# A change to a kernel

A Trainium2 kernel in raw Bass. Each change is traced through the code before it is run; then its result is given, and at the end why.

## The inputs

From the reference program:

~~~python
D_MODEL = 1024
BATCH = 1
SEQ = 512
DEPTH = 2
CHUNK = 64
N_META = 16
N_A_LAYERS = DEPTH // 2
N_B_LAYERS = DEPTH - N_A_LAYERS
D_RNN = 3 * D_MODEL // 2
N_LRU_BLOCKS = 16
LRU_BLOCK = D_RNN // N_LRU_BLOCKS
LRU_C = 8.0
CONV_A_WIDTH = 4
N_FOX_HEADS = 16
FOX_HEAD_DIM = D_MODEL // N_FOX_HEADS
Q_BLOCK = 128
D_FF = ((8 * D_MODEL // 3 + 255) // 256) * 256
CONV_F_WIDTH = 3
DN_ALPHA = (2 * DEPTH) ** 0.25
DN_BETA = (8 * DEPTH) ** -0.25
LN_EPS = 1e-5
HEAD_DIM = 64
NORM_EPS = 1e-6
D_FF_2 = 2752
A_HEADS = 6
A_WIDTH = 384
A_DECAY_LORA = 32
A_AAA_LORA = 32
A_GATE_LORA = 64
A_MV_LORA = 16
A_GN_EPS = 64e-5
A_SLAB = (384, 384, 384, 32, 32, 64)
A_IN = 1280
B_HEADS = 6
B_WIDTH = 384
B_KV_LATENT = 128
B_IDX_HEADS = 8
B_IDX_DIM = 64
B_TOPK_MAX = 256
B_QUERY_BLOCK = 128
B_SLAB = (384, 128, 512, 64, 8)
B_IN = 1096
C_HEADS = 4
C_WIDTH = 256
C_CHUNK = 128
C_ROPE_BASE = 10000.0
C_SLAB = (256, 256, 256, 256)
C_IN = 1024
D_MIX = 1024
N_IN = 3400
def setup_inputs(seed=0):
    out = dict(first_inputs(seed))
    for name, value in second_inputs(seed + 1).items():
        if name != "x":
            out[name + "_2"] = value
    return out
def setup_inputs(seed=0):
    import zlib
    import numpy as np
    out = dict(_drawn_inputs(seed))
    spreads = {}
    factors = {'a_b_r': 8.0,
     'a_b_i': 8.0,
     'f_conv_b': 3.07,
     'ffn1_norm_2': 3.091,
     'rwkv_w2_2': 2.676,
     'rwkv_a0_2': 2.773,
     'rwkv_k_k_2': 7.607,
     'rwkv_k_a_2': 4.726,
     'rwkv_ln_w_2': 5.591,
     'rwkv_ln_b_2': 8.0,
     'rwkv_vres_mu_2': 11.649,
     'rwkv_v0_2': 17.129,
     'dsa_kv_norm_2': 8.0,
     'ffn2_norm_2': 4.489,
     'final_norm_2': 7.888}
    for name, (base, spread) in spreads.items():
        noise = np.random.default_rng([zlib.crc32(name.encode()), seed]).standard_normal(out[name].shape)
        drawn = base * np.exp(spread * noise) if base else spread * noise
        out[name] = __import__('jax').numpy.asarray(drawn.astype(out[name].dtype))
    for name, factor in factors.items():
        out[name] = (out[name] * factor).astype(out[name].dtype)
    return out
~~~

## The kernel

This version passes the check below. Parts that the changes do not touch are left out, as marked.

~~~python
import concourse.bass as bass
from concourse import mybir
from contextlib import ExitStack, contextmanager
import math
import numpy as np
FP32 = mybir.dt.float32
FP32R = mybir.dt.float32r
ALU = mybir.AluOpType
ACT = mybir.ActivationFunctionType
AX = mybir.AxisListType
P = 128
D = 1024
KT = D // P
SEQ = 512
META = 16
T1 = SEQ + META
# ... lines 17 to 28 left out
HEADS1 = 16
HD = 64
QB = 128
NEG = -1.0e30
# ... lines 33 to 38 left out
    def psum(self, ps, bank, row=0, rows=P):
# ... lines 40 to 60 left out
def vector_columns():
    cols, at = {}, 0
    def add(name, n):
        nonlocal at
        cols[name] = (at, n)
# ... lines 66 to 101 left out
        self.ps = ctx.enter_context(nc.psum_tensor("psum", [P, 8, 512], FP32))
# ... lines 103 to 109 left out
        at, _ = COLS[name]
# ... lines 111 to 119 left out
def lru_stage(nc, m, d, following):
    a = m.lru
    G, U = N_RNN // 3, 2 * N_RNN
    HALF = S1.width
# ... lines 124 to 126 left out
    pairs = [(0, 0), (1, 0), (0, 1), (1, 1), (2, 1), (1, 2), (2, 2)]
    pads = [a.pads[:, j, :] for j in range(3)]
# ... lines 129 to 133 left out
    with stage(nc, "lru", "loaded0", "loaded1", "loaded2", "loaded3", "mix_loaded", "preloaded", "x_hi", "x_lo", "w_hi", *tokens, "vec_loaded", "const",
# ... lines 135 to 177 left out
        def _(pe):
            def unit(u):
# ... lines 180 to 182 left out
                for h in range(2):
                    cols = slice(h * HALF, (h + 1) * HALF)
# ... lines 185 to 192 left out
            def mix(g):
                pe.wait_ge(s["mix_lo"], g + 1)
                pe.wait_ge(s["c_lo"], 3 * g + 3)
                for j in range(3):
                    uses = [n for n, (k, to) in enumerate(pairs) if to == j]
                    for gate, (out, psum) in enumerate((("r_out", "r_psum"), ("i_out", "i_psum"))):
                        if 3 * g + j:
                            pe.wait_ge(s[out], 3 * g + j)
                        for h in range(2):
                            for n in uses:
                                w = slice((7 * gate + n) * P, (7 * gate + n + 1) * P)
                                t, cols = 3 * g + pairs[n][0], slice(h * HALF, (h + 1) * HALF)
# ... lines 205 to 220 left out
        def _(act):
            def split_hi(u):
                act.wait_ge(s[f"loaded{u % 4}"], 16 * (u // 4) + 16)
                if u >= 3:
                    act.wait_ge(s["unit_done"], u - 2)
                nc.scalar.copy(m.ws.hi[:, u % 3, :], m.raw[:, u % 4, :]).then_inc(s["w_hi"], 1)
# ... lines 227 to 232 left out
            def open_gate(g, j):
                u = first_gate(g) + j
                act.wait_ge(s["unit_done"], u + 1)
                if g:
                    act.wait_ge(s["product"], 3 * (g - 1) + j + 1)
                nc.scalar.activation(S1.sbuf(opened[j]), S1.psum(m.ps, 2 * (u % 2)), ACT.Gelu_apprx_tanh).then_inc(
                    s["emptied"], 1)
            def gates(g, j):
# ... lines 241 to 244 left out
                nc.scalar.activation(S1.sbuf(rr[j]), S1.psum(m.ps, 4), ACT.Tanh, bias=half_r[:, t:t + 1],
                                     scale=0.5).then_inc(s["r_out"], 1)
                act.wait_ge(s["i_psum"], t + 1)
                nc.scalar.activation(S1.sbuf(ii[j]), S1.psum(m.ps, 6), ACT.Tanh, bias=half_i[:, t:t + 1],
                                     scale=0.5).then_inc(s["i_out"], 1)
# ... lines 250 to 308 left out
        def _(dve):
            own = Own(dve, s["vec_own"])
            def split_lo(u):
                dve.wait_ge(s["w_hi"], u + 1)
                nc.vector.tensor_tensor(m.ws.lo[:, u % 3, :], m.raw[:, u % 4, :], m.ws.hi[:, u % 3, :].bitcast(FP32),
                                        ALU.subtract).then_inc(s["w_lo"], 1)
# ... lines 315 to 336 left out
            def gated(g, j):
                t, c = 3 * g + j, conv(g, j)
                dve.wait_ge(s["i_out"], t + 1)
                own.then(nc.vector.scalar_tensor_tensor(ii[j], ii[j], 1.0, c, ALU.add, ALU.mult))
                own.wait()
                dve.wait_ge(s["exp_ready"], t + 1)
                own.then(nc.vector.scalar_tensor_tensor(ii[j], rr[j], 1.0, ii[j], ALU.add, ALU.mult))
# ... lines 344 to 425 left out
        self.hi, self.lo = hi, lo
class Rms:
# ... lines 428 to 430 left out
    def split_hi(self, act, k):
        self.nc.scalar.activation(self.m.xs.hi[:, k, :], self.x(k), ACT.Copy, scale=self.m.col(self.gain, k)).then_inc(
            self.s["x_hi"], 1)
    def split_lo(self, dve, k):
        dve.wait_ge(self.s["x_hi"], KT * self.p + k + 1)
        self.nc.vector.scalar_tensor_tensor(self.m.xs.lo[:, k, :], self.x(k), self.m.col(self.gain, k),
                                            self.m.xs.hi[:, k, :].bitcast(FP32), ALU.mult, ALU.subtract).then_inc(
            self.s["x_lo"], 1)
# ... lines 439 to 453 left out
    def root(self, act):
        act.wait_ge(self.s["sq_psum"], self.p + 1)
        self.nc.scalar.activation(self.m.rstd, self.m.ps[:, 7, :], ACT.Sqrt, scale=1.0 / D,
                                  bias=self.m.eps[:, 1:2]).then_inc(self.s["std_ready"], 1)
# ... lines 458 to 461 left out
class Stream:
# ... lines 463 to 465 left out
        self.nc, self.m, self.s, self.units = nc, m, s, units
        self.n_hi = self.n_lo = 0
    def cols(self, u):
        return self.units[u].shape[1]
    def load_all(self, sp, preloaded=0, ahead_of=None, other=None):
# ... lines 471 to 479 left out
    def split_hi(self, act, upto):
        while self.n_hi < min(upto, len(self.units)):
            u = self.n_hi
            act.wait_ge(self.s[f"loaded{u % self.RAW}"], 16 * (u // self.RAW) + 16)
            if u >= self.SLOTS:
                act.wait_ge(self.s["unit_done"], u - self.SLOTS + 1)
            self.nc.scalar.copy(self.m.ws.hi[:, u % self.SLOTS, 0:self.cols(u)],
                                self.m.raw[:, u % self.RAW, 0:self.cols(u)]).then_inc(self.s["w_hi"], 1)
            self.n_hi += 1
    def split_lo(self, dve, upto):
        while self.n_lo < min(upto, len(self.units)):
            u = self.n_lo
            dve.wait_ge(self.s["w_hi"], u + 1)
            w = slice(0, self.cols(u))
            self.nc.vector.tensor_tensor(self.m.ws.lo[:, u % self.SLOTS, w], self.m.raw[:, u % self.RAW, w],
                                         self.m.ws.hi[:, u % self.SLOTS, w].bitcast(FP32), ALU.subtract).then_inc(
                self.s["w_lo"], 1)
            self.n_lo += 1
    def multiply(self, pe, u, bank, x, k0, start, stop, ready=None, tiles=None):
        pe.wait_ge(self.s["w_lo"], u + 1)
        hi, lo, n = self.m.ws.hi, self.m.ws.lo, self.cols(u) // P
# ... lines 501 to 518 left out
    def place(name, shape, at, dtype=FP32):
# ... lines 520 to 524 left out
    m.raw = place("raw", [P, 4, KT * P], base + 56 * KB)
# ... lines 526 to 544 left out
        self.kind, self.layer, self.gain, self.units = kind, layer, gain, units
# ... lines 546 to 550 left out
def chain_parts(d, what):
    parts = []
    for kind, l, f in what:
        gain, units = {"ffn": lambda: (f"ffn{f}_norm{l}", swiglu_units(d[f"swi{f}_in"][l], d[f"swi{f}_out"][l])),
# ... lines 555 to 559 left out
def chain_stage(nc, m, d, name, what):
    x = lambda k: m.x[:, k, META:T1]
    parts = chain_parts(d, what)
    units = [u for part in parts for u in part.units]
    NO, NV, NR, GATE, TURN = 16, 2, 10, 13, 17
    N = NO + NV + NR
    rwkv = m.low.rearrange("p (n t) -> p n t", t=SEQ)
    pads = [m.work[:, j, 0:SEQ + 1] for j in range(4)]
# ... lines 568 to 570 left out
    with stage(nc, name, *Stream.SIGNALS, *Rms.SIGNALS, "y_hi", "y_lo", "scaled", "silu_ready", "product", "hidden",
# ... lines 572 to 591 left out
        def _(pe):
# ... lines 593 to 610 left out
            for part, rms in zip(parts, norm):
# ... lines 612 to 629 left out
                elif part.kind == "mix_in":
                    first_units(part, rms, (0, 1))
                    for u in range(2, N):
                        if u >= 6:
                            pe.wait_ge(s["emptied"], u - 5)
                        st.multiply(pe, part.u + u, u % 6, m.xs, 0, True, True)
                    pe.wait_ge(s["emptied"], N)
# ... lines 637 to 645 left out
        def _(act):
# ... lines 647 to 651 left out
            if parts[0].kind == "mix_out":
                for k in range(KT):
                    if k == 4:
                        st.split_hi(act, 1)
                    nc.scalar.copy(m.hs.hi[:, k, :], m.y[:, k, 0:SEQ]).then_inc(s["y_hi"], 1)
# ... lines 657 to 666 left out
            for part, rms, following in zip(parts, norm, follows):
# ... lines 668 to 675 left out
                if part.kind == "ffn":
                    st.split_hi(act, u + 4)
                    for t in range(FT2):
# ... lines 679 to 682 left out
                        nc.scalar.copy(m.hs.hi[:, t, :], m.mid[t % 2]).then_inc(s["hidden_hi"], 1)
# ... lines 684 to 688 left out
                elif part.kind == "mix_in":
                    for v in range(N):
                        st.split_hi(act, u + v + 4)
                        if v == GATE + 3:
                            for g in (GATE, GATE + 1):
                                act.wait_ge(s["emptied"], g + 1)
                                nc.scalar.activation(m.other[:, g, :], m.other[:, g, :], ACT.Silu).then_inc(s["gated"], 1)
                        if TURN <= v < TURN + 4:
                            i = v - TURN
                            act.wait_ge(s["emptied"], 9 + i + 1)
# ... lines 699 to 703 left out
        def _(dve):
# ... lines 705 to 709 left out
            def empty(part, t, scale):
                nc.vector.scalar_tensor_tensor(x(t), m.ps[:, 6 + t % 2, :], scale, x(t), ALU.mult, ALU.add).then_inc(
                    s["out_ready"], 1)
            if parts[0].kind == "mix_out":
                for k in range(KT):
# ... lines 715 to 717 left out
                    nc.vector.tensor_tensor(m.hs.lo[:, k, :], m.y[:, k, 0:SEQ], m.hs.hi[:, k, :].bitcast(FP32),
                                            ALU.subtract).then_inc(s["y_lo"], 1)
# ... lines 720 to 729 left out
            for part, rms, following in zip(parts, norm, follows):
# ... lines 731 to 740 left out
                if part.kind == "ffn":
                    st.split_lo(dve, u + 4)
                    for t in range(FT2):
# ... lines 744 to 756 left out
                        nc.vector.tensor_tensor(m.hs.lo[:, t, :], mid, m.hs.hi[:, t, :].bitcast(FP32),
                                                ALU.subtract).then_inc(s["hidden_lo"], 1)
                    u += 2 * FT2
                    for t in range(KT):
# ... lines 761 to 764 left out
                        st.split_lo(dve, u + 3 * t + 6)
                elif part.kind == "mix_in":
                    for j in range(4):
                        own.then(nc.vector.memset(pads[j][:, 0:1], 0.0))
                    own.wait()
                    for v in range(N):
                        st.split_lo(dve, u + v + 4)
                        r = v - NO - NV
                        if r >= 0:
                            dst = pads[r % 4][:, 1:1 + SEQ]
                        elif v >= NO:
# ... lines 776 to 781 left out
                        nc.vector.tensor_tensor(dst, m.ps[:, v % 6, :], m.rstd, ALU.mult).then_inc(s["emptied"], 1)
                        if TURN + 2 <= v < TURN + 6:
# ... lines 784 to 790 left out
                            nc.vector.tensor_tensor(z, z, swapped[i], ALU.add).then_inc(s["turned"], 1)
                        if r >= 0:
                            pad = pads[r % 4]
                            dve.wait_ge(s["emptied"], v + 1)
                            own.then(nc.vector.tensor_tensor(diff[r % 4], pad[:, 0:SEQ], pad[:, 1:1 + SEQ], ALU.subtract))
# ... lines 796 to 798 left out
                    dve.wait_ge(s["v_psum"], 1)
                    nc.vector.tensor_copy(m.ret_v[:, :, :], m.ps[:, 4:8, 0:256]).then_inc(s["v_ready"], 1)
                else:
# ... lines 802 to 811 stand in the diff
    vT = at.heads[:, 6, :]
    v = [at.values[:, b, :].rearrange("p (n f) -> p n f", f=P) for b in range(2)]
    logits = lambda s, hh: at.logits[:, 2 * (s % 2) + hh, :]
    peak, shift, total = [lambda s, hh, k=k: m.stat[:, 4 * k + 2 * (s % 2) + hh:4 * k + 2 * (s % 2) + hh + 1]
                          for k in range(3)]
    scores = [m.ps[:, 2 + 2 * hh:4 + 2 * hh, :].rearrange("p b t -> p (b t)") for hh in range(2)]
    turned_bank = lambda use: (1, 6)[use % 2]
# ... lines 819 to 837 stand in the diff
                    sp.wait_ge(s_["masked"], 10 * (t - 1))
                for hh in range(2):
                    sp.dma_start(at.bias[:, 2 * (t % 2) + hh, :], m.c_dram[2 * t + hh:2 * t + hh + 1, :].broadcast_to(
                        [P, T1])).then_inc(s_[f"bias{t % 2}"], 16)
            sp.dma_start(at.forget_raw[:, :], d["forget_w"]).then_inc(s_["forget_loaded"], 16)
            for n in range(4):
                sp.sem_inc(s_[f"loaded{n}"], 16)
            sp.wait_ge(s_["c_ready"], 1)
            sp.dma_start(m.c_dram, c).then_inc(s_["c_stored"], 16)
# ... lines 847 to 859 stand in the diff
        def _(pe):
            def forget():
                pe.wait_ge(s_["forget_lo"], 1)
                for k in range(KT):
                    w = slice(k * HEADS1, (k + 1) * HEADS1)
                    for h in range(2):
                        cols = slice(h * HALF, (h + 1) * HALF)
                        for q, (a, b) in enumerate(((at.forget_w.hi, m.xs.hi), (at.forget_w.hi, m.xs.lo),
                                                    (at.forget_w.lo, m.xs.hi))):
                            last = nc.tensor.matmul(m.ps[0:HEADS1, 6 + h, 0:HALF], a[:, w], b[:, k, cols],
                                                    start=(k == 0 and q == 0), stop=(k == KT - 1 and q == 2))
                last.then_inc(s_["forget_psum"], 1)
            def chunk(n):
                unit, h = n // 2, n % 2
                cols = slice(h * HALF, (h + 1) * HALF)
                pe.wait_ge(s_["w_lo"], unit + 1)
                if n:
                    pe.wait_ge(s_["chunk_out"], n)
                for k in range(KT):
                    w = slice(k * P, (k + 1) * P)
                    for q, (a, b) in enumerate(((m.ws.hi, m.xs.hi), (m.ws.hi, m.xs.lo), (m.ws.lo, m.xs.hi))):
                        last = nc.tensor.matmul(m.ps[:, 0, 0:HALF], a[:, unit % 2, w], b[:, k, cols],
                                                start=(k == 0 and q == 0), stop=(k == KT - 1 and q == 2))
                last.then_inc(s_["chunk_psum"], 1)
            def score(s):
# ... lines 885 to 891 stand in the diff
                    if b <= a:
                        continue
                    diag = b > i * QB >= a
# ... lines 895 to 903 left out
            def turn(s, hh):
                n, i, use = rows_of(s % NQ), s % NQ, turns(s, hh)
                pe.wait_ge(s_["prob_ready"], 2 * s + hh + 1)
                pe.wait_ge(s_["turn_out"], use - 1)
# ... lines 908 to 910 left out
                                     logits(s, hh)[0:n, b * QB:b * QB + r], m.ident[0:n, 0:n])
                    last = nc.tensor.transpose(dst, src, one) if n == QB else nc.tensor.matmul(
                        dst, src, one, start=True, stop=True)
# ... lines 914 to 920 stand in the diff
                    last = nc.tensor.transpose(m.ps[:, turned_bank(use), b * P:(b + 1) * P], vT[:, b * P:(b + 1) * P],
                                               m.ident[:, :])
                last.then_inc(s_["turned"], 1)
                if t:
                    pe.wait_ge(s_["turn_out"], use)
                nc.tensor.matmul(m.ps[0:rows_of(4), turned_bank(use + 1), 0:P], vT[:, 4 * P:T1], m.ident[:, :],
                                 start=True, stop=True).then_inc(s_["turned"], 1)
            def weigh(s):
                t, i = s // NQ, s % NQ
                j, n = t % 2, rows_of(i)
                if i == 0:
                    pe.wait_ge(s_["turn_out"], value_turns(t) + 2)
                pe.wait_ge(s_["turn_out"], turns(s, 1) + 1)
                if s:
                    pe.wait_ge(s_["out_done"], s)
# ... lines 936 to 939 left out
                                                at.probT[0:r, hh, b * n:(b + 1) * n], start=(b == 0), stop=(b == i))
                last.then_inc(s_["weighed"], 1)
            forget()
# ... lines 943 to 949 stand in the diff
            for s in range(STEPS):
# ... lines 951 to 963 stand in the diff
        @block.scalar
        def _(act):
            def split_hi(n):
                act.wait_ge(s_[f"loaded{n % 4}"], 16 * (n // 4) + 16)
                if n >= 2:
# ... lines 969 to 983 stand in the diff
                    act.wait_ge(s_["shift_ready"], 2 * s + hh + 1)
                    x = logits(s, hh)[0:n, 0:nk]
                    nc.scalar.activation(x, x, ACT.Exp, scale=SCALE, bias=shift(s, hh)[0:n],
                                         accum_out=total(s, hh)[0:n]).then_inc(s_["exp_done"], 1)
            def keep_turned(s, hh):
                n, i, use = rows_of(s % NQ), s % NQ, turns(s, hh)
                act.wait_ge(s_["turned"], use + 1)
                full = n * (i + 1) if n == QB else n * i
                ins = nc.scalar.copy(at.probT[:, hh, 0:full], m.ps[:, turned_bank(use), 0:full])
                if n < QB:
                    ins = nc.scalar.copy(at.probT[0:n, hh, full:full + n], m.ps[0:n, turned_bank(use), full:full + n])
                ins.then_inc(s_["turn_out"], 1)
            def keep_values(t):
                use, j = value_turns(t), t % 2
                act.wait_ge(s_["turned"], use + 1)
                nc.scalar.copy(v[j][:, 0:4, :], m.ps[:, turned_bank(use), :].rearrange("p (n f) -> p n f", f=P)).then_inc(
                    s_["turn_out"], 1)
                act.wait_ge(s_["turned"], use + 2)
# ... lines 1002 to 1009 stand in the diff
            nc.scalar.copy(ident_r, m.ident[:, :]).then_inc(s_["marked"], 1)
            nc.scalar.copy(causal_r, m.causal[:, :]).then_inc(s_["marked"], 1)
            split_hi(1)
            act.wait_ge(s_["forget_psum"], 1)
            own = Own(act, s_["soft_own"])
            own.then(nc.scalar.activation(S1.sbuf(soft), S1.psum(m.ps, 6, rows=HEADS1), ACT.Abs, bias=forget_bias))
            own.wait()
# ... lines 1017 to 1047 stand in the diff
            def split_lo(n):
                dve.wait_ge(s_["w_hi"], n + 1)
                nc.vector.tensor_tensor(m.ws.lo[:, n % 2, :], m.raw[:, n % 4, :], m.ws.hi[:, n % 2, :].bitcast(FP32),
                                        ALU.subtract).then_inc(s_["w_lo"], 1)
            def stabilise(s):
                t, n, nk = s // NQ, rows_of(s % NQ), keys_of(s % NQ)
                if s % NQ == 0:
                    dve.wait_ge(s_[f"bias{t % 2}"], 32 * (t // 2) + 32)
                for hh in range(2):
                    dve.wait_ge(s_["scored"], 2 * s + hh + 1)
                    nc.vector.tensor_tensor_reduce(out=logits(s, hh)[0:n, 0:nk], in0=scores[hh][0:n, 0:nk],
                                                   in1=at.bias[0:n, 2 * (t % 2) + hh, 0:nk], scale=1.0, scalar=4.0 * NEG,
# ... lines 1060 to 1065 left out
            def normalise(s):
                n, nk = rows_of(s % NQ), keys_of(s % NQ)
                for hh in range(2):
                    dve.wait_ge(s_["exp_done"], 2 * s + hh + 1)
                    nc.vector.reciprocal(total(s, hh)[0:n], total(s, hh)[0:n]).then_inc(s_["total_ready"], 1)
                for hh in range(2):
                    dve.wait_ge(s_["total_ready"], 2 * s + hh + 1)
                    x = logits(s, hh)[0:n, 0:nk]
                    nc.vector.tensor_scalar(x, x, total(s, hh)[0:n], None, ALU.mult).then_inc(s_["prob_ready"], 1)
            def finish(s):
                t, i = s // NQ, s % NQ
# ... lines 1077 to 1091 stand in the diff
            split_lo(0)
            split_lo(1)
            own = Own(dve, s_["low_own"])
            dve.wait_ge(s_["soft_own"], 1)
            own.then(nc.vector.tensor_scalar(S1.sbuf(low), S1.psum(m.ps, 6, rows=HEADS1), forget_bias, 0.0, ALU.add,
# ... lines 1097 to 1099 left out
            own.then(nc.vector.tensor_tensor(low, low, soft, ALU.subtract))
# ... lines 1101 to 1105 left out
            for n in range(2, 5):
                split_lo(n)
            stabilise(0)
            normalise(0)
            for s in range(STEPS):
                t, i = s // NQ, s % NQ
                if s:
# ... lines 1113 to 1125 stand in the diff
    def place(name, shape, dtype=FP32, where=None):
        nonlocal at
        t = nc.alloc_sbuf_tensor_at(f"one_{name}", shape, dtype, offset=at if where is None else where)
# ... lines 1129 to 1133 left out
    m.ws = Split(place("w_hi", [P, 3, KT * P], FP32R), place("w_lo", [P, 3, KT * P], FP32R))
    m.raw = place("raw", [P, 4, KT * P])
    hi = at
    m.hs = Split(place("h_hi", [P, FT, T1], FP32R), place("h_lo", [P, FT, T1], FP32R))
    lo = hi + FT * row
    work = at
    m.pads = place("pads", [P, 4, T1 + 4])
    m.convs = place("convs", [P, 4, T1])
# ... lines 1142 to 1145 left out
    a.pads = place("lru_pads", [P, 3, T1 + 3], FP32, hi + (N_RNN + 6) * row)
    a.gates = place("lru_gates", [P, 9, T1], FP32, lo + N_RNN * row)
    a.raw = place("lru_mix", [P, 14 * P], FP32, work)
# ... lines 1149 to 1151 left out
    m.outs = Split(place("out_hi", [P, KT, T1], FP32R, hi), place("out_lo", [P, KT, T1], FP32R, lo))
# ... lines 1153 to 1155 left out
    a.bias = place("bias", [P, 4, T1], FP32, end + 7 * row)
# ... lines 1157 to 1159 left out
    a.attended = place("attended", [P, 2, T1], FP32, end + 4 * row)
# ... lines 1161 to 1175 left out
def layer_stage(nc, m, d, l, following=()):
    HALF, IN = S1.width, 2 * FT
    x = lambda k: m.x[:, k, :]
    out_units, ffn_units = layer_units(d, l)
    units = out_units + ffn_units
# ... lines 1181 to 1184 left out
    pads = [[m.pads[:, 2 * j + g, 0:T1 + 2] for g in range(2)] for j in range(2)]
    convs = [[m.convs[:, 2 * j + g, :] for g in range(2)] for j in range(2)]
# ... lines 1187 to 1189 left out
    with stage(nc, f"layer{l}", *Stream.SIGNALS, "preloaded", "out_ready", "summed", "square", "squares_summed", "sum_psum",
# ... lines 1191 to 1194 left out
        def _(sp):
            st.load_all(sp, 4)
            for slot, source in enumerate(following):
                sp.wait_ge(s["w_lo"], len(units) - 3 + slot)
                sp.dma_start(m.raw[:, slot, 0:source.shape[1]], source).then_inc(s["preloaded"], 16)
# ... lines 1200 to 1202 left out
        def _(pe):
            def multiply(u, bank, src, k0, start, stop, tiles=None, ready=None):
                pe.wait_ge(s["w_lo"], u + 1)
                n = st.cols(u) // P
                tiles = tiles or (0, n)
                for k in range(*tiles):
# ... lines 1209 to 1211 left out
                    for h in range(2):
                        cols = slice(h * HALF, (h + 1) * HALF)
# ... lines 1214 to 1245 left out
            for t in range(2, FT):
                pe.wait_ge(s["emptied"], t - 1)
                for g in range(2):
                    multiply(OU + 2 * t + g, 4 * (t % 2) + 2 * g, m.xs, 0, True, True)
            pe.wait_ge(s["emptied"], FT - 1)
            output(KT, U2, m.hs, THIRDS)
            pe.wait_ge(s["emptied"], FT)
            sums(1)
        @block.scalar
        def _(act):
# ... lines 1256 to 1260 left out
            def root(p):
                act.wait_ge(s["var_ready"], p + 1)
                nc.scalar.activation(rstd, squared, ACT.Sqrt, bias=m.eps[:, 0:1]).then_inc(s["std_ready"], 1)
            def affine(p, name, k, split):
                act.wait_ge(s["scaled"], KT * p + k + 1)
                if split:
                    nc.scalar.activation(m.xs.hi[:, k, :], x(k), ACT.Identity, scale=m.col(f"{name}_g{l}", k),
                                         bias=m.col(f"{name}_b{l}", k)).then_inc(s["x_hi"], 1)
                    act.wait_ge(s["x_hi"], KT * p + k + 1)
                nc.scalar.activation(x(k), x(k), ACT.Identity, scale=m.col(f"{name}_g{l}", k),
                                     bias=m.col(f"{name}_b{l}", k)).then_inc(s["x_ready"], 1)
# ... lines 1272 to 1280 left out
            for t in range(FT):
# ... lines 1282 to 1287 left out
                nc.scalar.copy(S1.sbuf(pads[j][0][:, 2:2 + T1]), S1.psum(m.ps, 4 * j)).then_inc(s["evacuated"], 1)
                nc.scalar.copy(S1.sbuf(pads[j][1][:, 2:2 + T1]), S1.psum(m.ps, 4 * j + 2)).then_inc(s["emptied"], 1)
                st.split_hi(act, u + 5)
                act.wait_ge(s["convolved"], t + 1)
                nc.scalar.activation(convs[j][0], convs[j][0], ACT.Gelu_apprx_tanh).then_inc(s["gelu"], 1)
                act.wait_ge(s["product"], t + 1)
                nc.scalar.copy(m.hs.hi[:, t, :], convs[j][1]).then_inc(s["hidden_hi"], 1)
# ... lines 1295 to 1303 left out
        def _(dve):
            own = Own(dve, s["own"])
            def empty(o, t):
                n = o + t
                nc.vector.scalar_tensor_tensor(S1.sbuf(x(t)), S1.sbuf(x(t)), ALPHA, S1.psum(m.ps, 2 * (t % 2)), ALU.mult,
                                               ALU.add).then_inc(s["out_ready"], 1)
                dve.wait_ge(s["out_ready"], n + 1)
                if t == 0:
                    nc.vector.tensor_copy(total, x(0)).then_inc(s["summed"], 1)
                else:
                    dve.wait_ge(s["summed"], n)
                    nc.vector.tensor_tensor(total, total, x(t), ALU.add).then_inc(s["summed"], 1)
                dve.wait_ge(s["square"], n + 1)
                if t == 0:
                    nc.vector.tensor_copy(squared, squares[0]).then_inc(s["squares_summed"], 1)
                else:
                    dve.wait_ge(s["squares_summed"], n)
                    nc.vector.tensor_tensor(squared, squared, squares[t % 2], ALU.add).then_inc(s["squares_summed"], 1)
            def variance(p):
# ... lines 1323 to 1329 left out
                nc.vector.scalar_tensor_tensor(S1.sbuf(squared), S1.psum(m.ps, 6), 1.0 / D, S1.sbuf(rstd), ALU.mult,
                                               ALU.subtract).then_inc(s["var_ready"], 1)
# ... lines 1332 to 1343 left out
            def rest(p, k):
                dve.wait_ge(s["x_ready"], KT * p + k + 1)
                nc.vector.tensor_tensor(m.xs.lo[:, k, :], x(k), m.xs.hi[:, k, :].bitcast(FP32), ALU.subtract).then_inc(
# ... lines 1347 to 1351 left out
            for t in range(KT):
# ... lines 1353 to 1355 left out
                empty(0, t)
                st.split_lo(dve, u + 3)
            variance(0)
            normalise(0, True)
            for t in range(FT):
                j, u = t % 2, OU + 2 * t
                st.split_lo(dve, u + 4)
                for g in range(2):
                    dve.wait_ge((s["evacuated"], s["emptied"])[g], t + 1)
                    if t >= 2 and g == 0:
                        dve.wait_ge(s["hidden_lo"], t - 1)
                    c, pad = convs[j][g], pads[j][g]
# ... lines 1368 to 1375 left out
                st.split_lo(dve, u + 5)
                dve.wait_ge(s["gelu"], t + 1)
                dve.wait_ge(s["pads_free"], t + 1)
                nc.vector.tensor_tensor(convs[j][1], convs[j][0], convs[j][1], ALU.mult).then_inc(s["product"], 1)
                dve.wait_ge(s["hidden_hi"], t + 1)
                nc.vector.tensor_tensor(m.hs.lo[:, t, :], convs[j][1], m.hs.hi[:, t, :].bitcast(FP32),
                                        ALU.subtract).then_inc(s["hidden_lo"], 1)
            for t in range(KT):
                u = U2 + 3 * t
                st.split_lo(dve, u + 5)
                dve.wait_ge(s["unit_done"], u + 3)
                empty(KT, t)
                st.split_lo(dve, u + 6)
            variance(1)
            normalise(1, l == 0)
# ... lines 1391 to 1397 stand in the diff
RET_COLS = 4 * SEQ
HIDDEN = -3.0e38
TAKEN = -3.4e38
# ... lines 1401 to 1433 left out
        at = lambda t, i: three(t[:, i:i + N])
        self.r, self.k, self.v = at(low, 0), at(low, N), at(low, 2 * N)
        self.lo = low[:, 3 * N:3 * N + SEQ]
# ... lines 1437 to 1458 left out
def rwkv_prepare_stage(nc, m, layer, d):
# ... lines 1460 to 1466 left out
    place = lambda u: 4 + u if u < FIRST else 6 + heads[u][1] % 2
# ... lines 1468 to 1470 left out
    with stage(nc, f"rwkv_prep{layer}", "loaded", "lo_ready", "mv_ready", "z_psum", "z_out", "cum_ready", "exp_out", "sq_ready",
# ... lines 1472 to 1543 left out
        def _(act):
            nc.scalar.activation(w.lo[0:32, :], w.lo[0:32, :], ACT.Sigmoid, scale=2.0).then_inc(s["lo_opened"], 1)
            nc.scalar.activation(w.lo[64:128, :], w.lo[64:128, :], ACT.Sigmoid).then_inc(s["lo_ready"], 1)
# ... lines 1547 to 1555 left out
            for c in range(C):
# ... lines 1557 to 1561 left out
                nc.scalar.copy(w.g[:, c, :], m.ps[:, 2, :]).then_inc(s["z_out"], 1)
# ... lines 1563 to 1568 left out
            for c in range(C):
                act.wait_ge(s["cum_ready"], c + 1)
                nc.scalar.activation(w.neg[:, c, :], w.cum[:, c, :], ACT.Exp, scale=-DECAY)
                nc.scalar.activation(w.el[:, c, :], w.cum[:, c, :], ACT.Exp, scale=DECAY).then_inc(s["exp_out"], 1)
# ... lines 1573 to 1671 left out
def rwkv_recurrence_stage(nc, m, layer):
# ... lines 1673 to 1675 left out
    cols = lambda h: slice(h * HD, (h + 1) * HD)
# ... lines 1677 to 1685 left out
    chunk = lambda x, h, t, c: x[half(h), h // 2, t * P + 64 * c:t * P + 64 * c + 64]
    pairs = [(h, c) for n in range(3) for h, c in ((2 * n, 0), (2 * n + 1, 1), (2 * n, 1), (2 * n + 1, 0))]
# ... lines 1688 to 2022 left out
class Late:
    def __init__(self, m):
        ring = m.ring[:, :, :].rearrange("p a b -> p (a b)")
        slot = lambda t, i: t[:, i * SEQ:(i + 1) * SEQ]
# ... lines 2027 to 2042 left out
def mixers_end_stage(nc, m, layer, d):
# ... lines 2044 to 2050 left out
    gate = [m.other[:, 13 + i, :] for i in range(2)]
# ... lines 2052 to 2054 left out
    NA, NR = len(dsa), len(ret)
# ... lines 2056 to 2066 left out
    with stage(nc, f"mixers_end{layer}", "w_loaded", "const_loaded", "mean_psum", "centred", "f_squared", "f_sums", "f_root",
# ... lines 2068 to 2229 left out
        def _(act):
# ... lines 2231 to 2262 left out
            for u, (b, h) in enumerate(dsa):
# ... lines 2264 to 2274 left out
                elif u == RET_SUMS:
                    act.wait_ge(s["y_sums"], 1)
                    nc.scalar.activation(e.y_factor, m.ps[:, 7, 0:4 * NT], ACT.Sqrt, scale=1.0 / HD,
                                         bias=m.eps[:, 1:2]).then_inc(s["y_root"], 1)
# ... lines 2279 to 2281 left out
        def _(dve):
            own = Own(dve, s["own"])
            def evict(i):
                kind, u = stream[i]
                dve.wait_ge(s["scored"], i + 1)
                if kind == "dsa":
# ... lines 2288 to 2291 left out
                    nc.vector.tensor_tensor_reduce(out=e.logits[u % LB][:, 0:n], in0=m.ps[:, bank(i), 0:n], in1=keys[b],
                                                   scale=1.0, scalar=4.0 * NEG, op0=ALU.add, op1=ALU.max,
# ... lines 2294 to 2357 left out
                nc.vector.tensor_scalar(x, x, total[u % LB], None, ALU.mult).then_inc(s["prob_ready"], 1)
# ... lines 2359 to 2394 left out
def weight_tiles(w, cols, rows=P):
# ... lines 2396 to 2420 left out
def layout(a):
# ... lines 2422 to 2426 left out
        at, n = COLS[name]
# ... lines 2428 to 2469 left out
        lo = np.zeros((P, 768), w.dtype)
# ... lines 2471 to 2481 left out
        at = slice(n % 4 * LRU, (n % 4 + 1) * LRU)
        mix[n // 4, 0, at, at], mix[n // 4, 1, at, at] = a["a_w_r"][0, n], a["a_w_i"][0, n]
    pairs = [(0, 0), (1, 0), (0, 1), (1, 1), (2, 1), (1, 2), (2, 2)]
# ... lines 2485 to 2487 left out
    A["attn_w"] = np.concatenate([weight_tiles(qg[:, :D], P), weight_tiles(kv[:, :D], P),
                                  weight_tiles(kv[:, D:2 * D], P), weight_tiles(qg[:, D:], P)], axis=2)
# ... lines 2490 to 2518 left out
~~~

## The check

Each version is built for the chip and then run in the instruction-level simulator with its race detector on. The run must end, and the outputs must be finite and agree with the reference within bounds. A version can fail by a data race, a semaphore race, a deadlock, NaN or inf, wrong values, a read of memory that it has not written, or a refusal by the build. The simulator fills memory that was never written with NaN and refuses most reads of bytes that still belong to an earlier tile.

## Change 1, to the kernel above

~~~diff
--- before.py
+++ after.py
@@ -802,10 +802,27 @@
                     for k in range(KT):
                         nc.vector.scalar_tensor_tensor(x(k), x(k), m.col(part.gain, k), m.rstd, ALU.mult,
                                                        ALU.mult).then_inc(s["final_ready"], 1)
+def attention_units():
+    pairs = HEADS1 // 2
+    units = [(0, q) for q in range(3)]
+    for t in range(pairs - 1):
+        units += [(t + 1, q) for q in range(3)] + ([(t // 2, 3)] if t % 2 == 0 else [])
+    return units + [(t, 3) for t in range(pairs // 2, pairs)]
+def attention_weights(d, t, q):
+    return d["attn_w"][t][:, q * KT * P:(q + 1) * KT * P]
 def attention_stage(nc, m, d, following):
     at = m.attend
     PAIRS, NQ, HALF = HEADS1 // 2, 5, S1.width
     STEPS = PAIRS * NQ
+    Q, K, V, GATE = range(4)
+    units = attention_units()
+    place = {unit: n for n, unit in enumerate(units)}
+    UNITS, AHEAD, EARLY = len(units), 6, PAIRS // 2
+    fill = [(2, 2, 2, 2, 0) if t % 2 == 0 or t == PAIRS - 1 else (2, 2, 1, 1, 0) for t in range(PAIRS)]
+    counts = [n for pair in fill for n in pair]
+    chunks_of = lambda s: range(AHEAD + sum(counts[:s]), AHEAD + sum(counts[:s + 1]))
+    split_by = lambda s: min((AHEAD + sum(counts[:s])) // 2 + 2, UNITS)
+    emptied = lambda t, q: 2 * place[t, q] + 2
     rows_of = lambda i: min(QB, T1 - i * QB)
     keys_of = lambda i: min((i + 1) * QB, T1)
     qT, kT, gate = [[at.heads[:, 3 * b + k, :] for b in range(2)] for k in range(3)]
@@ -819,19 +836,20 @@
     turns = lambda s, hh: 2 + 12 * (s // NQ) + 2 * (s % NQ) + hh
     value_turns = lambda t: 12 * t
     ident_r, causal_r = at.marks[:, 0:P], at.marks[:, P:2 * P]
+    attended = [m.convs[:, t, :] if t < 4 else m.pads[:, t - 4, 0:T1] for t in range(PAIRS)]
     soft, low, c = [at.forget[0:HEADS1, k, :] for k in range(3)]
     forget_bias = m.col("kv_f_b", 0, HEADS1)
     with stage(nc, "attend", "loaded0", "loaded1", "loaded2", "loaded3", "forget_loaded", "bias0", "bias1", "c_stored",
                "preloaded", "forget_hi", "forget_lo", "marked", "w_hi", "w_lo", "forget_psum",
                "soft_own", "soft_ready", "low_own", "c_ready", "chunk_psum", "chunk_out", "scored", "masked", "shift_ready",
-               "exp_done", "total_ready", "prob_ready", "turned", "turn_out", "weighed", "out_done", "gate_ready", "out_hi",
+               "exp_done", "total_ready", "prob_ready", "turned", "turn_out", "weighed", "out_done", "gate_ready", "gated", "out_hi",
                "out_lo") as (block, s_):
         @block.sync
         def _(sp):
             def load(n):
                 if n >= 4:
                     sp.wait_ge(s_["w_lo"], n - 3)
-                sp.dma_start(m.raw[:, n % 4, :], d["attn_w"][n // 4][:, n % 4 * KT * P:(n % 4 + 1) * KT * P]).then_inc(
+                sp.dma_start(m.raw[:, n % 4, :], attention_weights(d, *units[n])).then_inc(
                     s_[f"loaded{n % 4}"], 16)
             def bias(t):
                 if t >= 2:
@@ -847,13 +865,13 @@
             sp.wait_ge(s_["c_stored"], 16)
             bias(0)
             bias(1)
-            for n in range(4, 4 * PAIRS):
+            for n in range(4, UNITS):
                 load(n)
-                if n % 4 == 1 and n >= 12:
-                    bias(n // 4 - 1)
-            bias(PAIRS - 1)
+                t, q = units[n - 3]
+                if q == V and t >= 2:
+                    bias(t)
             for slot, source in enumerate(following):
-                sp.wait_ge(s_["w_lo"], 4 * PAIRS + slot - 3)
+                sp.wait_ge(s_["w_lo"], UNITS + slot - 3)
                 sp.dma_start(m.raw[:, slot, 0:source.shape[1]], source).then_inc(s_["preloaded"], 16)
             sp.wait_ge(s_["preloaded"], 16 * len(following))
         @block.tensor
@@ -885,7 +903,7 @@
                 t, i = s // NQ, s % NQ
                 j, n, nk = t % 2, rows_of(i), keys_of(i)
                 if i == 0:
-                    pe.wait_ge(s_["chunk_out"], 8 * t + 4)
+                    pe.wait_ge(s_["chunk_out"], emptied(t, K))
                 if s:
                     pe.wait_ge(s_["masked"], 2 * s)
                 for a, b in ((0, min(nk, 512)), (512, nk)):
@@ -914,7 +932,7 @@
                 last.then_inc(s_["turned"], 1)
             def turn_values(t):
                 use = value_turns(t)
-                pe.wait_ge(s_["chunk_out"], 8 * t + 6)
+                pe.wait_ge(s_["chunk_out"], emptied(t, V))
                 if t:
                     pe.wait_ge(s_["turn_out"], use - 1)
                 for b in range(4):
@@ -943,7 +961,7 @@
             pe.wait_ge(s_["soft_own"], 1)
             pe.wait_ge(s_["low_own"], 1)
             pe.wait_ge(s_["marked"], 2)
-            for n in range(8):
+            for n in range(AHEAD):
                 chunk(n)
             turn_values(0)
             score(0)
@@ -951,13 +969,12 @@
                 t, i = s // NQ, s % NQ
                 if s + 1 < STEPS:
                     score(s + 1)
-                filler = i < 4 and t + 1 < PAIRS
-                if filler:
-                    chunk(8 * (t + 1) + 2 * i)
+                for n in chunks_of(s)[0:1]:
+                    chunk(n)
                 turn(s, 0)
                 turn(s, 1)
-                if filler:
-                    chunk(8 * (t + 1) + 2 * i + 1)
+                for n in chunks_of(s)[1:2]:
+                    chunk(n)
                 if i == 4 and t + 1 < PAIRS:
                     turn_values(t + 1)
                 weigh(s)
@@ -969,15 +986,15 @@
                     act.wait_ge(s_["chunk_psum"], 2 * (n - 1))
                 nc.scalar.copy(m.ws.hi[:, n % 2, :], m.raw[:, n % 4, :]).then_inc(s_["w_hi"], 1)
             def empty(n):
-                t, q, h = n // 8, n % 8 // 2, n % 2
+                (t, q), h = units[n // 2], n % 2
                 act.wait_ge(s_["chunk_psum"], n + 1)
-                if q == 3 and t >= 2:
-                    act.wait_ge(s_["out_done"], NQ * (t - 1))
+                if q == GATE and t >= 2:
+                    act.wait_ge(s_["gated"], t - 1)
                 dst = (qT[t % 2], kT[t % 2], vT, gate[t % 2])[q]
                 nc.scalar.copy(dst[:, h * HALF:(h + 1) * HALF], m.ps[:, 0, 0:HALF]).then_inc(s_["chunk_out"], 1)
             def open_gate(t):
-                act.wait_ge(s_["chunk_out"], 8 * t + 8)
-                nc.scalar.activation(gate[t % 2], gate[t % 2], ACT.Sigmoid).then_inc(s_["gate_ready"], 1)
+                act.wait_ge(s_["chunk_out"], emptied(t, GATE))
+                nc.scalar.activation(gate[t % 2], gate[t % 2], ACT.Tanh, scale=0.5).then_inc(s_["gate_ready"], 1)
             def exponentiate(s):
                 n, nk = rows_of(s % NQ), keys_of(s % NQ)
                 for hh in range(2):
@@ -1002,8 +1019,8 @@
                 nc.scalar.copy(v[j][0:rows_of(4), 4, :], m.ps[0:rows_of(4), turned_bank(use + 1), 0:P]).then_inc(
                     s_["turn_out"], 1)
             def round_out(t):
-                act.wait_ge(s_["out_done"], NQ * (t + 1))
-                nc.scalar.copy(m.outs.hi[:, t, :], at.attended[:, t % 2, :]).then_inc(s_["out_hi"], 1)
+                act.wait_ge(s_["gated"], t + 1)
+                nc.scalar.mul(m.outs.hi[:, t, :], attended[t], 0.5).then_inc(s_["out_hi"], 1)
             act.wait_ge(s_["forget_loaded"], 16)
             nc.scalar.copy(at.forget_w.hi[:, :], at.forget_raw[:, :]).then_inc(s_["forget_hi"], 1)
             split_hi(0)
@@ -1017,31 +1034,35 @@
             own.then(nc.scalar.activation(soft, soft, ACT.Exp, scale=-1.0))
             own.wait()
             nc.scalar.activation(soft, soft, ACT.Ln, bias=1.0).then_inc(s_["soft_ready"], 1)
-            for n in range(8):
+            for n in range(AHEAD):
                 empty(n)
-                if n % 2 and n // 2 + 2 <= 4:
+                if n % 2:
                     split_hi(n // 2 + 2)
-            open_gate(0)
             keep_values(0)
             exponentiate(0)
             for s in range(STEPS):
                 t, i = s // NQ, s % NQ
-                filler = i < 4 and t + 1 < PAIRS
-                if filler and 4 * (t + 1) + i + 1 < 4 * PAIRS:
-                    split_hi(4 * (t + 1) + i + 1)
+                for n in range(split_by(s - 1) if s else 5, split_by(s)):
+                    split_hi(n)
                 if s + 1 < STEPS:
                     exponentiate(s + 1)
-                if filler:
-                    empty(8 * (t + 1) + 2 * i)
+                for n in chunks_of(s)[0:1]:
+                    empty(n)
                 keep_turned(s, 0)
                 keep_turned(s, 1)
-                if filler:
-                    empty(8 * (t + 1) + 2 * i + 1)
-                if i == 0 and t:
-                    round_out(t - 1)
+                for n in chunks_of(s)[1:2]:
+                    empty(n)
                 if i == 4 and t + 1 < PAIRS:
                     keep_values(t + 1)
-                    open_gate(t + 1)
+                if t == PAIRS - 1:
+                    if i:
+                        round_out(EARLY + i - 2)
+                    if i < 4:
+                        open_gate(EARLY + i)
+                elif t % 2 == 0 and i == 4:
+                    open_gate(t // 2)
+                elif t % 2 and i == 1:
+                    round_out(t // 2)
             round_out(PAIRS - 1)
         @block.vector
         def _(dve):
@@ -1077,15 +1098,16 @@
                 n = rows_of(i)
                 cols = slice(i * QB, i * QB + n)
                 dve.wait_ge(s_["weighed"], s + 1)
+                nc.vector.tensor_copy(attended[t][:, cols], m.ps[:, 7, 0:n]).then_inc(s_["out_done"], 1)
+            def gated(t):
                 dve.wait_ge(s_["gate_ready"], t + 1)
-                if t >= 2 and i == 0:
-                    dve.wait_ge(s_["out_lo"], t - 1)
-                nc.vector.tensor_tensor(at.attended[:, t % 2, cols], m.ps[:, 7, 0:n], gate[t % 2][:, cols],
-                                        ALU.mult).then_inc(s_["out_done"], 1)
+                dve.wait_ge(s_["out_done"], NQ * (t + 1))
+                nc.vector.scalar_tensor_tensor(attended[t], gate[t % 2], 1.0, attended[t], ALU.add, ALU.mult).then_inc(
+                    s_["gated"], 1)
             def rest_of_out(t):
                 dve.wait_ge(s_["out_hi"], t + 1)
-                nc.vector.tensor_tensor(m.outs.lo[:, t, :], at.attended[:, t % 2, :], m.outs.hi[:, t, :].bitcast(FP32),
-                                        ALU.subtract).then_inc(s_["out_lo"], 1)
+                nc.vector.scalar_tensor_tensor(m.outs.lo[:, t, :], attended[t], 0.5, m.outs.hi[:, t, :].bitcast(FP32),
+                                               ALU.mult, ALU.subtract).then_inc(s_["out_lo"], 1)
             dve.wait_ge(s_["forget_hi"], 1)
             nc.vector.tensor_tensor(at.forget_w.lo[:, :], at.forget_raw[:, :], at.forget_w.hi[:, :].bitcast(FP32),
                                     ALU.subtract).then_inc(s_["forget_lo"], 1)
@@ -1113,13 +1135,22 @@
                     finish(s - 1)
                 if s + 1 < STEPS:
                     stabilise(s + 1)
-                if i < 4 and 4 * (t + 1) + i + 1 < 4 * PAIRS:
-                    split_lo(4 * (t + 1) + i + 1)
+                for n in range(split_by(s - 1) if s else 5, split_by(s)):
+                    split_lo(n)
                 if s + 1 < STEPS:
                     normalise(s + 1)
-                if i == 0 and t:
-                    rest_of_out(t - 1)
+                if t == PAIRS - 1:
+                    if i < 4:
+                        gated(EARLY + i - 1)
+                    if i >= 2:
+                        rest_of_out(EARLY + i - 3)
+                elif t % 2 and i == 0:
+                    gated(t // 2)
+                elif t % 2 and i == 2:
+                    rest_of_out(t // 2)
             finish(STEPS - 1)
+            gated(PAIRS - 1)
+            rest_of_out(PAIRS - 2)
             rest_of_out(PAIRS - 1)
 def part_one_memory(nc, m):
     at = -(-nc.sbuf_base // 32) * 32
@@ -1391,7 +1422,7 @@
 def part_one(nc, m, d):
     part_one_memory(nc, m)
     lru_stage(nc, m, d, layer_units(d, 0)[0][0:4])
-    layer_stage(nc, m, d, 0, [d["attn_w"][0][:, n * KT * P:(n + 1) * KT * P] for n in range(4)])
+    layer_stage(nc, m, d, 0, [attention_weights(d, t, q) for t, q in attention_units()[0:4]])
     attention_stage(nc, m, d, layer_units(d, 1)[0][0:4])
     layer_stage(nc, m, d, 1)
 TOPK = 128
~~~

### Trace

1. Hunks in order.
   - New `attention_units` and `attention_weights`, plus `units`, `place`, `fill`, `counts`, `chunks_of`, `split_by` and `emptied`: unit order, step fill, semaphore targets.
   - `attended`: eight rows, in `m.convs` (0..3) and `m.pads` (4..7), replacing `at.attended`. New semaphore `gated`.
   - SP: loads follow `units`; bias DMAs sit after the load whose `units[n - 3]` is a V; following loads wait on `UNITS`.
   - PE: score and value waits use `emptied`; `AHEAD` = 6 chunks; fill comes from `chunks_of`. PSUM bank 0 is unchanged.
   - ACT: `empty`, the Tanh gate, `round_out` by `mul` 0.5, new split and gate schedule.
   - DVE: `finish` copies bank 7; new `gated(t)`; `rest_of_out` becomes a scaled subtract; new schedule.
   - `part_one`: preloads `units[0:4]`.

2. Unit list by hand. It starts (0,Q),(0,K),(0,V). t=0 adds (1,Q..V),(0,G) at 3..6; t=1 adds pair 2 at 7..9; t=2 adds pair 3 at 10..12 and (1,G) at 13. Then 14..16 are pair 4, 17..19 pair 5, 20 (2,G), 21..23 pair 6, 24..26 pair 7, 27 (3,G), and 28..31 the gates of 4..7. UNITS = 32. The fill sums are 8·5 + 6·3 = 58, plus 6 ahead = 64 = 2·32. Every chunk is issued once on PE and emptied once on ACT.

3. Weights. `layout` concatenates Q, K, V, gate halves, matching `Q, K, V, GATE = range(4)`. The previous stage preloads (0,Q),(0,K),(0,V),(1,Q), which are `units[0:4]`. The contents agree with how `empty` routes them.

4. Are operands ready when PE uses them? Score(5) at s=4 waits `emptied(1,K)` = 10; chunks 6..13 are emptied by s=3. `turn_values(1)` waits 12, met at s=2. In an odd pair, counts (2,2,1,1,0) put chunks 18 and 19 at s=7 and s=8, and `turn_values(2)` at s=9 waits `emptied(2,V)` = 20. Pair 7: V is unit 26, target 54, chunk 53 at s=32; `turn_values(7)` is at s=34. All targets lie behind their waits.

5. Overwrite of `qT`, `kT` and `vT`. `empty` for pair t+1 runs after `chunk_psum` of a chunk issued in pair t. The last score of pair t-1 and `turn_values(t)` were issued before that on PE. Matmuls complete in program order by the Trainium skill's TensorE page, so `chunk_psum` covers them.

6. Splits. ACT does 0 and 1, then 2, 3, 4 after odd empties; DVE does 0..4. `split_by(0)` = 5, `split_by(1)` = 6, so s=1 splits unit 5, waiting `chunk_psum` >= 8, that is chunk 7, issued at s=0. Middle: `split_by(7)` = (6+12)//2+2 = 11, `split_by(8)` = 11, `split_by(9)` = 12. Last: `split_by(35)` = 30, 36 gives 31, 37 gives 32 and it stays. At step s the highest n is U+1 with U finished units, and the wait is `2 * (n - 1)` = 2U. Every unit is split once, always before PE reaches its chunk; slot n%2 is free by that same wait.

7. Could SP stall? `bias(2)` follows load(12) (`units[9]`), waits `masked` >= 10, reached by stabilise(4) at DVE step 3, and is needed by stabilise(10) at step 9. `bias(7)` follows load(29), whose `w_lo` >= 26 is met at s=29; stabilise(35) runs at DVE step 34. `masked` >= 60 comes at step 28. Load(13) is first needed at s=12. All of t = 2..7 appear once, since `n - 3` spans 1..28. Following slot 0 waits `w_lo` >= 29, the split of unit 28, the last tenant of raw slot 0; slots 1..3 match likewise.

8. Gate buffers. (0,G) is emptied at s=3, opened at s=4, used by `gated(0)` at s=5, rounded by ACT at s=6, subtracted by DVE at s=7. (2,G) reuses gate[0] at s=23 and waits `gated` >= 1, met long before. (3,G) at s=33 waits 2, and `gated(1)` ran at s=15.

9. The tail is the tight place. ACT s=35: empty 56/57 for (4,G) waits `gated` >= 3, from s=25; then `open_gate(4)`. ACT s=36: (5,G) waits 4, from DVE `gated(3)` at s=35, which needs `gate_ready` >= 4 from s=34. ACT s=37: (6,G) waits 5, from `gated(4)` at DVE s=36, needing the open of s=35. ACT s=38: (7,G) waits 6, from `gated(5)` at DVE s=37, needing the open of s=36.
   DVE work before each gate is `finish(s-1)`, `stabilise(s+1)`, the step's `split_lo(n)` if it has one, and `normalise(s+1)`. These need only earlier PE and ACT work plus the step's `split_hi(n)`, `exponentiate(s+1)` and `score(s+1)`, which ACT and PE issue before their waits of that step. No cycle forms. `round_out(5)` at s=38 and `round_out(6)` at s=39 wait `gated` 6 and 7, from DVE 37 and 38. After the loop `finish(39)`, `gated(7)`, `rest_of_out(6)`, `rest_of_out(7)` match ACT's final `round_out(7)`.

10. Counts for `gated(t)`: `out_done` >= 5(t+1). At s=35 `gated(3)` needs 20 with 35 reached; `gated(6)` at s=38 needs 35; `gated(7)` needs 40, after `finish(39)`. That wait also covers the same-engine read-after-write the Trainium skill's VectorE page warns about. `rest_of_out` reads after `out_hi`, which ACT raises only after `gated`.

11. Removed waits. `finish` once waited `out_lo` to reuse two rows; eight distinct rows remove that need. The gate reuse wait moved from `out_done` to `gated`, the true reader. PE still waits `out_done` >= s before writing bank 7.

12. Arithmetic. sigmoid(x) = 0.5(tanh(x/2)+1). The code forms (tanh+1)·attended; hi rounds half of it and lo is half of it minus hi. Halving is exact, so the split is consistent. Operand legality: bank 7 is the only PSUM input of the copy, everything else is SBUF FP32, and hi and lo go to FP32R tiles.

13. Are `m.convs` and `m.pads` free during attention? `row` holds T1 floats, and slices `0:T1` fit the T1+4 pads. They lie after both `h_hi` and `h_lo`, while `outs` starts at `hi` and `lo`. The base `end` of the attention buffers and some placements are left out, so overlap cannot be excluded from print. Layer 1 needs zero edges in pads; its initialisation is left out too. However, `lru_mix` at `work` already overlays pads before layer 0, so layer 0 cannot rely on an earlier clearing.

14. Weighing. No printed line yields a race, cycle, wrong count or wrong value. The riskiest new access is the in-place `gated(t)` on `attended[t]` with reused gate rows; `dve.wait_ge(s_["out_done"], NQ * (t + 1))` and `act.wait_ge(s_["gated"], t - 1)` close it. The residual risk is the unseen placement of attention buffers against `work`. The forecast is that the version passes.

Verdict before the run: it passes the check (chance of passing: 85 in 100).

### Result

The version passed the check. It also gave the right result on a Trainium2 chip.

## Why change 1 passed

A near version deadlocked:

~~~text
DeadlockException: Deadlock detected!
simulate(): machine quiescent with 9 timeline(s) still parked — deadlock:
  Core 0: DVE waits for an instruction of its own.
  Core 0: DVE is stuck at I-12265 (TensorScalarPtr, kernel.py:1105): attend_out_done (Sem130) is 39 and must be >= 40. DVE I-12269 (TensorCopy, kernel.py:1101) would add 1, but comes 2 instructions after this wait, on the same engine.
[cut]
~~~

From that version to this one:

~~~diff
--- before.py
+++ after.py
@@ -1141,5 +1141,6 @@
                     normalise(s + 1)
                 if t == PAIRS - 1:
-                    gated(EARLY + i - 1)
+                    if i < 4:
+                        gated(EARLY + i - 1)
                     if i >= 2:
                         rest_of_out(EARLY + i - 3)
~~~

The change was easiest to break in the tail of the DVE schedule. `gated(t)` waits `dve.wait_ge(s_["out_done"], NQ * (t + 1))`, and DVE's own `finish` raises `out_done`. The rule, read from the code and the message, is that an engine waiting on its own semaphore must have issued the needed increments earlier in its program.

At step s, `finish(s - 1)` has run, so `out_done` reaches s. In the last pair, s = 35 to 38 call `gated(3)` to `gated(6)`, needing 20, 25, 30 and 35 with 35 to 38 reached. `gated(7)` needs 40. `if i < 4:` keeps it out of s = 39, and it follows `finish(STEPS - 1)`.

The near version lacked that guard. At s = 39 it called `gated(EARLY + 4 - 1)`, which is `gated(7)`, with `out_done` at 39. The message says exactly this: 39, must be >= 40, and the missing `TensorCopy` I-12269 "comes 2 instructions after this wait, on the same engine". The instruction between is likely the subtract of `rest_of_out(5)`.

Across engines, the `empty` calls of (5,G), (6,G) and (7,G) each wait on a `gated` that DVE issues one step earlier, after the `open_gate` of the step before that, and (4,G) at s = 35 waits on `gated(2)` from s = 25, so no cycle closes.

The trace in hindsight. The forecast was right. Steps 9 and 10 decided it: they placed `finish(39)` before `gated(7)` and counted "`gated(7)` needs 40, after `finish(39)`", the order that the near version broke. Neither step names the `if i < 4:` guard. Step 13 rested on left-out lines: the value of `end`, the size of `row` and the clearing of the pad edges. The pass settles those doubts for the simulator, and the right result on the chip supports it.

To carry over. When work is moved into a software-pipelined loop whose `finish` runs one step late, compare each same-engine wait in the last iteration with the increments that engine has already issued, and check that what needs the final one stands after the loop's closing `finish`.
